# A change to a kernel

A Trainium2 kernel in raw Bass. Each change is traced through the code before it is run; then its result is given, and at the end why.

## The inputs

From the reference program:

~~~python
D_MODEL = 1024
BATCH = 1
SEQ = 256
DEPTH = 2
HEAD_DIM = 64
ROPE_THETA = 10000.0
RMS_EPS = 1e-6
N_BRANCH = 3
A_HEADS = 6
A_WIDTH = A_HEADS * HEAD_DIM
A_BLOCK = 256
A_TOPK = 3
A_QCHUNK = 32
B_HEADS = 6
B_WIDTH = B_HEADS * HEAD_DIM
B_KV_DIM = HEAD_DIM
B_TOPK = 256
B_IDX_HEADS = 4
B_IDX_DIM = HEAD_DIM
B_QCHUNK = 128
C_GROUPS = ((128, 1), (512, 4), (2048, 16))
C_SLOTS = 4
C_HEADS = C_SLOTS * len(C_GROUPS)
C_WIDTH = C_SLOTS * HEAD_DIM
C_BLOCK = 128
IN_SPLITS = (A_WIDTH, A_WIDTH, A_WIDTH, A_WIDTH,
             B_WIDTH, B_KV_DIM, B_KV_DIM, B_WIDTH, B_IDX_HEADS * B_IDX_DIM, B_IDX_DIM, B_IDX_HEADS,
             C_HEADS * HEAD_DIM, C_HEADS * HEAD_DIM, C_HEADS * HEAD_DIM, C_WIDTH,
             N_BRANCH * D_MODEL)
IN_WIDTH = sum(IN_SPLITS)
IN_OFFSETS = tuple(int(o) for o in np.cumsum(IN_SPLITS)[:-1])
CTX_LEN = 256
GRID_W = 64
N_MIXERS = 2
FFN_DIM = 2816
N_FOURIER_GROUPS = 4
FOURIER_GROUP_DIM = D_MODEL // N_FOURIER_GROUPS
N_MOD = 9
def setup_inputs(seed=0):
    out = dict(first_inputs(seed))
    for name, value in second_inputs(seed + 1).items():
        if name != "x":
            out[name + "_2"] = value
    return out
def setup_inputs(seed=0):
    import zlib
    import numpy as np
    out = dict(_drawn_inputs(seed))
    spreads = {}
    factors = {'norm_g': 3.55,
     'final_norm_g': 2.718,
     'ada_b_2': 3.807,
     'norm_g_2': 5.257,
     'final_g_2': 7.962,
     'four_b_2': 55.212}
    for name, (base, spread) in spreads.items():
        noise = np.random.default_rng([zlib.crc32(name.encode()), seed]).standard_normal(out[name].shape)
        drawn = base * np.exp(spread * noise) if base else spread * noise
        out[name] = jnp.asarray(drawn.astype(out[name].dtype))
    for name, factor in factors.items():
        out[name] = (out[name] * factor).astype(out[name].dtype)
    return out
~~~

## The kernel

This version passes the check below. Parts that the changes do not touch are left out, as marked.

~~~python
from contextlib import ExitStack, contextmanager
import numpy as np
import concourse.bass as bass
from concourse import mybir
F32 = mybir.dt.float32
F32R = mybir.dt.float32r
F16 = mybir.dt.float16
BF16 = mybir.dt.bfloat16
ACT = mybir.ActivationFunctionType
ALU = mybir.AluOpType
AX_X = mybir.AxisListType.X
P = 128
D = 1024
KT = D // P
T = 256
TT = T // P
HD = 64
LAYERS = 2
# ... lines 19 to 26 left out
RING = 4
AHEAD = 3
VG, VW = 3, 408
DOWN = (6, 5, 6, 5)
CW = KT * P
LINE = 16
PITCH = CW + 4 * LINE
W8 = ((CW, LINE),) * RING
WIDE = ((CW, 0),) * RING
WV = ((2 * VW, 0),) * RING
# ... lines 37 to 42 stand in the diff
RH = 4
RDV = 512
ADA = 9 * KT
HALF = KT // 2 * P
PAIRS = FT
CLASSIC = 2
NS = PAIRS - CLASSIC
# ... lines 50 to 77 left out
MASK = {("tri", 0): (0, 128), ("d4", 0): (128, 128), ("d16", 0): (256, 128),
# ... lines 79 to 100 left out
UNITS = softmax_units()
# ... lines 102 to 125 left out
SUM_BANK = (7, 6)
# ... lines 127 to 130 left out
SLOT = {s: n for n, s in enumerate(SLOTS)}
BANK_USES = len(SLOTS) // 2
Y_UNITS = (12, 12, 12, 24, 28, 32, 16, 20)
assert len(TAIL) == 2 and len(SLOTS) == MIX + KT and len(SLOTS) % 2 == 0
# ... lines 135 to 141 stand in the diff
class Tally:
    def __init__(self, start=0):
# ... lines 144 to 151 left out
def turns(eng, count, *tallies):
# ... lines 153 to 156 left out
        yield i
    for (t, base, n), (_, k) in zip(kept, tallies):
# ... lines 159 to 165 stand in the diff
            return nc.alloc_sbuf_tensor_at(name, shape, dt, offset=offset)
        def size(shape, dt):
            n = 2 if dt in (F16, BF16) else 4
            for s in shape[1:]:
                n *= s
            return -(-n // 64) * 64
        def keep(name, shape, dt=F32):
            t = at(name, shape, dt, top[0])
            top[0] += size(shape, dt)
            return t
# ... lines 176 to 178 left out
        hh = keep("h_high", [P, KT, 2 * T], F32R)
        sg = at("sg", [P, KT, 2 * T], F32, top[0])
        hl = keep("h_low", [P, KT, 2 * T], F32R)
        raw = keep("raw", [P, RING, CW])
        wh = keep("w_high", [P, RING, PITCH], F32R)
        wl = keep("w_low", [P, RING, PITCH], F32R)
        cols = keep("cols", [P, NCOLS])
        ident = keep("ident", [P, P])
        ones = keep("ones", [P, P])
        identb = keep("identb", [P, P], BF16)
        rope2 = at("rope2", [P, 2, T], F32, top[0])
# ... lines 190 to 193 left out
        gate = keep("gate", [P, LAYERS * 3, KT, 2])
        eps = keep("eps", [P, 1])
        sq_at = top[0]
        sq = keep("sq", [P, 2, 2 * T])
# ... lines 198 to 200 left out
        tn = keep("tn", [P, 2, 2 * T])
        nb = at("norm_buf", [P, 4, 2 * T], F32, top[0] - size([P, 2, 2 * T], F32))
        yr = at("yr", [P, 4, T], F32, top[0])
        hn = keep("hn", [P, 2, 2 * T])
        lg = keep("lg", [P, 8])
# ... lines 206 to 211 stand in the diff
        nmax = keep("nmax", [P, NU])
        rmax = keep("rmax", [P, NU])
        rrec = keep("rrec", [P, NU])
        rs_token = keep("rs_token", [P, TT])
# ... lines 216 to 251 left out
        ada_lent = at("ada_up_lent", [P, 4, 2 * T], F32, h_at)
        ada_kept = at("ada_down", [P, ADA_BUFFERS, 2, T], F32, h_at + 4 * tile)
        ada_up = [ada_own[:, 0, :, :], ada_own[:, 1, :, :], ada_lent[:, 0:2, T:2 * T], ada_lent[:, 2:4, T:2 * T]]
        ada_down = [ada_kept[:, j, :, :] for j in range(ADA_BUFFERS)]
# ... lines 256 to 266 stand in the diff
        gated_both = at("gated", [P, 2 * TT, RH * RDV], F32R, a4.at)
        vr = a4("vr", [P, 2 * TT, RH * RDV])
        sgr = a4("sgr", [P, 2 * KT, T])
        dist = a4("dist", [P, 2, 4, T])
# ... lines 271 to 277 left out
        ps = ctx.enter_context(nc.psum_tensor("ps", [P, 8, 512], F32))
        def sem(name):
            return ctx.enter_context(nc.semaphore(name))
        landed = [sem(f"landed{j}") for j in range(RING)]
# ... lines 282 to 314 left out
        hi_done = sem("hi_done")
        lo_done = sem("lo_done")
        chunk_done = sem("chunk_done")
        emptied_d = sem("emptied_d")
        emptied_a = sem("emptied_a")
        sq_done = sem("sq_done")
# ... lines 321 to 341 left out
        f1_done = sem("f1_done")
# ... lines 343 to 354 stand in the diff
        rs_out = sem("rs_out")
# ... lines 356 to 361 left out
        dve_step = sem("dve_step")
        act_step = sem("act_step")
        pool_step = sem("pool_step")
        half_done = sem("half_done")
        tail_out = sem("tail_out")
# ... lines 367 to 415 left out
        tile_high = sem("act_tile_high")
# ... lines 417 to 422 stand in the diff
        def slot_bank(n):
# ... lines 424 to 436 left out
        later = {}
# ... lines 438 to 444 left out
        def xk(k, halves):
            return x[:, 0:halves, bass.ds(k, 1), :].rearrange("p a k t -> p a (k t)")
        def both(ap, halves):
            return ap.rearrange("p (a t) -> p a t", a=halves)
# ... lines 449 to 452 left out
        def gated_tile(f):
            at_ = RDV * (f // 4) + T * (f % 2)
# ... lines 455 to 459 left out
        def half_slot(t, s):
            lo = LINE + HALF * (s % 2)
            return t[:, s // 2, lo:lo + HALF]
        def raw_half(j, h):
            return raw[:, j, HALF * h:HALF * h + HALF]
# ... lines 465 to 487 left out
        def _(e):
# ... lines 489 to 496 left out
            def load(m0, n, widths, src, first):
                with e.Fori(0, n // RING) as i:
                    for j in range(RING):
                        chunk(m0 + RING * i + j, j, widths, src, first + (i if widths is WD else RING * i + j))
# ... lines 501 to 572 left out
            def ffn(f):
# ... lines 574 to 601 left out
                def down_load(o, j):
                    at_ = sum(w for w, _ in WD[0:j])
                    w = WD[j][0]
                    e.dma_start(raw[:, j, 0:w], wd_d[KT * f + o, :, at_:at_ + w]).then_inc(landed[j], 16)
# ... lines 606 to 617 left out
                for j in range(RING):
                    e.wait_ge(lo_done, d0 + RING + j + 1)
                    down_load(1, j)
                u = FFN_ROWS + ADA_BUFFERS
                for o in range(KT - 1):
                    for j in range(RING):
# ... lines 624 to 627 left out
                        if o + 2 < KT:
                            e.wait_ge(lo_done, d0 + RING * (o + 2) + j + 1)
                            down_load(o + 2, j)
            ffn(0)
            load(later["four"][0], RING, W8, w2_d, 0)
            e.wait_ge(chunk_done, 1 + later["down0"][0] + RING * KT - RING + 1)
# ... lines 634 to 644 stand in the diff
            e.wait_ge(chunk_done, 1 + later["down2"][0] + RING * KT)
            e.dma_start(dist[:, :, :, :], dist_d.rearrange("p (a b t) -> p a b t", a=2, b=4)).then_inc(ret_tables_in, 16)
            e.dma_start(rope2[:, :, :], rope2_d.rearrange("p (a t) -> p a t", a=2)).then_inc(ret_tables_in, 16)
            load(later["rq"][0] + RING, 64 - RING, W8, w2_d, KT + RING)
            ffn(3)
            out_rows = out_d.rearrange("(a p) n -> p a n", p=P)
            for b in range(2):
                for tt, ready in ((0, rows_by_dve), (1, rows_by_act)):
                    part = slice(D // 2 * b, D // 2 * b + D // 2)
                    e.wait_ge(ready, b + 1)
                    e.dma_start(out_rows[:, tt, part], fin[:, tt, part]).then_inc(stored, 16)
            e.wait_ge(stored, 64)
        @block.scalar
        def _(e):
            n_sq, n_scaled, n_shifted = Tally(), Tally(), Tally()
            def split(lap, mm, c, width):
                e.wait_ge(landed[c % RING], 16 * lap + 16)
                if not (isinstance(mm, int) and mm < RING):
# ... lines 663 to 668 stand in the diff
                def turn(i, nxt, j0=0):
                    for j in range(RING):
                        c = j + AHEAD
                        w = widths[c] if c < RING else nxt and nxt[c % RING]
                        if w and j >= j0:
                            split(lap0 + i + c // RING, m0 + RING * i + c, c, w)
                        if empty:
                            empty(i, j)
                whole = n // RING - (after != widths)
                if begun:
                    turn(0, widths, 1)
                if whole - begun:
                    with turns(e, whole - begun) as i:
                        turn(i + 1 if begun else i, widths)
                if after != widths:
                    turn(whole, after)
            def stepped(base, widths, after, first, count, before=None, behind=None):
                m0, _, _, n = base
                for k in range(first, first + count):
                    i, j = divmod(k, RING)
                    c = j + AHEAD
                    w = after if k + AHEAD >= n else widths
                    if before:
                        before(k)
                    split(hybrid_lap(m0) + i + c // RING, m0 + RING * i + c, c, w[c % RING])
                    if behind:
                        behind(k)
# ... lines 696 to 722 left out
            n_relu, n_exp, n_copy, n_std, n_tail = Tally(), Tally(), Tally(), Tally(), Tally()
# ... lines 724 to 731 left out
            def high_tile(k, q, shift, dest, done, keep_plain=False):
# ... lines 733 to 735 left out
                if not keep_plain:
                    e.activation(dest(k, q), ps[:, slot, 0:T], ACT.Identity, bias=shift(k, q)).then_inc(done, 1)
# ... lines 738 to 740 left out
                e.activation(dest(k, q), ps[:, slot, 0:T], ACT.Identity, bias=shift(k, q)).then_inc(done, 1)
            def fourth(base, widths):
                split(base[0] // RING, base[0] + AHEAD, AHEAD, widths[AHEAD])
            def turned_by_act(n):
                b, r = divmod(n, 8)
                g, tt = divmod(r, 2)
                e.wait_ge(f1_done, n + 1)
                e.activation(pq[:, b, tt, g, :], ps[:, n % 4, 0:BINS], ACT.Copy).then_inc(f1_by_act, 1)
            def half_norms(l, jn, dest, done, nxt, widths, second=range(KT), between=lambda k: None, keep_plain=False):
# ... lines 750 to 762 left out
                def rest():
                    high_tile(3, 0, shift, dest, done, keep_plain)
                    tail_square(KT - 1, 1, sq[:, 1, :])
                    high_tile(4, 0, shift, dest, done, keep_plain)
# ... lines 767 to 773 stand in the diff
                        between(k)
                        high_tile(k, 1, shift, dest, done, keep_plain)
                return before_high, behind_high, rest
            for L in range(LAYERS):
# ... lines 778 to 780 left out
                def roots(k):
                    if k != 1:
                        return
                    e.wait_ge(sq_summed, n_sq())
# ... lines 785 to 803 left out
                for c in range(AHEAD, VN + AHEAD):
                    split(lap_of[0] + c // RING, m0 + c, c, WV[0] if c < VN else W8[0])
                    if 0 <= c - TILES_FROM < KT // 2:
                        for k in (2 * (c - TILES_FROM), 2 * (c - TILES_FROM) + 1):
                            e.wait_ge(scaled, n_scaled())
                            e.activation(hh[:, k, 0:T], ps[:, 6 + k % 2, 0:T], ACT.Copy).then_inc(norm_hi, 1)
# ... lines 810 to 1078 left out
            def last_up():
# ... lines 1080 to 1096 left out
                def silu(i, j):
# ... lines 1098 to 1101 left out
                    e.activation(tn[:, j // 2, 0:T], ps[:, j - 1, 0:T], ACT.Silu).then_inc(act_step, 1)
                phase((m0 + UNSCALED, d0 + UNSCALED, None, n - UNSCALED), W8, WD_LAST, silu)
            def down(f, steps, after):
# ... lines 1105 to 1112 left out
                def square(o):
# ... lines 1114 to 1116 left out
                    e.activation(both(ps[:, 3, :], 2), xk(o, 2), ACT.Square).then_inc(tile_squared, 1)
# ... lines 1118 to 1129 left out
                before_high, behind_high, rest = steps
                for j in range(RING):
                    c = j + AHEAD
                    if j == 1:
# ... lines 1134 to 1141 stand in the diff
                for n in ((2, 3, 4), (5,), (6,), (7,))[k] if k < 4 else ():
                    turned_by_act(n)
            up(0, n_split + 2 * KT)
            down(0, half_norms(0, 1, lambda k, q: flat(hf, k, T * q, T), normed, "four", WIDE, range(KT),
# ... lines 1146 to 1163 stand in the diff
                    table_for_sqrt()
# ... lines 1165 to 1171 stand in the diff
            for k in range(2, 4):
                high_tile(k, 0, shift, to_hh, norm_hi, True)
            tail_square(KT - 1, 1, sq[:, 1, :])
# ... lines 1175 to 1290 left out
        def _(e):
# ... lines 1292 to 1300 left out
            def split(mm, c, width):
                e.wait_ge(hi_done, mm + 1)
                w, at_ = width
                e.tensor_tensor(wl[:, c % RING, at_:at_ + w], raw[:, c % RING, 0:w],
                                wh[:, c % RING, at_:at_ + w].bitcast(F32), ALU.subtract).then_inc(lo_done, 1)
            def phase(base, widths, after, extra=None, n_own=(), begun=False):
                m0, n = base[0], base[3]
                def turn(i, nxt, j0=0):
                    for j in range(RING):
                        c = j + AHEAD
                        w = widths[c] if c < RING else nxt and nxt[c % RING]
                        if w and j >= j0:
                            split(m0 + RING * i + c, c, w)
                        if extra:
                            extra(i, j)
                whole = n // RING - (after != widths)
                if begun:
                    turn(0, widths, 1)
                if whole - begun:
                    with turns(e, whole - begun, *n_own) as i:
                        turn(i + 1 if begun else i, widths)
                if after != widths:
                    turn(whole, after)
# ... lines 1324 to 1367 left out
            def strassen_up(f):
# ... lines 1369 to 1447 left out
                e.sem_inc(lo_done, 2 * NS)
# ... lines 1449 to 1454 left out
            def ffn(f, halves, up, down, after):
# ... lines 1456 to 1462 left out
                if f == 3:
                    phase(later["up3"], up, down, act_low, ((n_act, 2),))
                    phase(later["down3"], down, after)
                    return
# ... lines 1467 to 1475 stand in the diff
            phase(later["rk"], WIDE, WIDE)
            phase(later["rv"], WIDE, W8)
            def head_low(h):
                for dv in range(4):
                    f = 4 * h + dv
                    high, low = gated_tile(f)
                    e.wait_ge(rhi, f + 1)
                    e.tensor_tensor(low, yr[:, dv, :], high.bitcast(F32), ALU.subtract).then_inc(rgn, 1)
# ... lines 1484 to 1493 left out
        def _(e):
            step = Tally()
            n_std, n_normed, n_nsplit = Tally(), Tally(), Tally()
            def no_squares(w):
                e.memset(sq[:, 0, 0:w], 0.0).then_inc(dve_step, 1)
                own(1)
            def add_squares(k, halves):
                e.tensor_tensor(both(sq[:, 1, 0:halves * T], halves), xk(k, halves), xk(k, halves), ALU.mult)\
                    .then_inc(dve_step, 1)
                own(1)
                e.tensor_tensor(sq[:, 0, 0:halves * T], sq[:, 0, 0:halves * T], sq[:, 1, 0:halves * T], ALU.add)\
                    .then_inc(dve_step, 1)
                own(1)
            def own(k):
                e.wait_ge(dve_step, step(k))
            def plain_low(L, k):
                e.wait_ge(norm_hi, 4 * KT * L + k + 1)
                e.scalar_tensor_tensor(out=hl[:, k, T:2 * T], in0=xk(k, 1)[:, 0, :], scalar=col("norm_g", L * KT + k),
                                       in1=hh[:, k, T:2 * T].bitcast(F32), op0=ALU.mult, op1=ALU.subtract)\
# ... lines 1513 to 1530 left out
            for b in range(2):
                dest = nb[:, b, :] if b else ps[:, 4, :]
# ... lines 1533 to 1837 left out
                    e.scalar_tensor_tensor(out=hl[:, k, T:2 * T], in0=new, scalar=col("norm_g", (L + 1) * KT + k),
                                           in1=hh[:, k, T:2 * T].bitcast(F32), op0=ALU.mult, op1=ALU.subtract)\
# ... lines 1840 to 2020 left out
            def tail_tile(lj, o, q, bank):
                xs = xk(o, 2)[:, q, :]
                e.scalar_tensor_tensor(out=xs, in0=ps[:, bank, T * q:T * q + T], scalar=gate[:, lj, o:o + 1, q], in1=xs,
                                       op0=ALU.mult, op1=ALU.add).then_inc(tail_out, 1)
                n_tail()
# ... lines 2026 to 2070 left out
            for k in range(KT):
                xs = xk(k, 1)[:, 0, :]
                e.scalar_tensor_tensor(out=xs, in0=xs, scalar=col("final_norm_g", k), in1=rs[:, 0:T], op0=ALU.mult,
                                       op1=ALU.mult).then_inc(dve_step, 1)
            own(KT)
            tail = down(0, 0, [(0, row) for row in range(3, 8)])
            def turned_by_dve(n):
                b, r = divmod(n, 8)
                g, tt = divmod(r, 2)
                e.wait_ge(f1_done, n + 1)
                e.tensor_copy(pq[:, b, tt, g, :], ps[:, n % 4, 0:BINS]).then_inc(f1_by_dve, 1)
# ... lines 2082 to 2098 left out
                    turned_by_dve(8 + k - 3)
            turned_by_dve(14)
# ... lines 2101 to 2171 stand in the diff
            scale_tile(3, 0, gain_of, rs_of[0])
            low_tile(2, 0, shift_of)
# ... lines 2174 to 2231 left out
            a0 = later["rg"][2]
# ... lines 2233 to 2344 left out
        def _(e):
# ... lines 2346 to 2352 left out
            def products(bank, j, tiles, k0, move, lo, n, first, last, ready=None, to=0, line=None):
                mh, ml = move
                if line is None:
                    line = LINE if n == T else 0
                for t in tiles:
                    w = slice(t * P + line, t * P + line + P)
                    k = k0 + t
                    if ready:
                        ready(k)
                    hi, low = mh[:, k, lo:lo + n], ml[:, k, lo:lo + n]
                    e.matmul(ps[:, bank, to:to + n], wh[:, j, w], hi, start=(first and t == tiles[0]), stop=False)
                    e.matmul(ps[:, bank, to:to + n], wh[:, j, w], low, start=False, stop=False)
                    end = e.matmul(ps[:, bank, to:to + n], wl[:, j, w], hi, start=False,
                                   stop=(last and t == tiles[-1]))
                return end
            h = (hh, hl)
            def one(bank, j, t, k, lo, n, first, last, line, to=None):
                w = slice(t * P + line, t * P + line + P)
                to = lo if to is None else to
                out, hi, low = ps[:, bank, to:to + n], hh[:, k, lo:lo + n], hl[:, k, lo:lo + n]
                e.matmul(out, wh[:, j, w], hi, start=first, stop=False)
                e.matmul(out, wh[:, j, w], low, start=False, stop=False)
                return e.matmul(out, wl[:, j, w], hi, start=False, stop=last)
# ... lines 2376 to 2584 left out
            def totals_of_tail(bank, q, *last):
                for _ in last:
                    n_tailsq()
                e.wait_ge(tail_sq, n_tailsq.now)
                total(bank, T, *(b[:, T * q:T * q + T] for b in (sq[:, 0, :],) + last))
# ... lines 2590 to 2758 left out
            e.wait_ge(emptied_d, 4 + later["four"][1] - RING)
            for n in range(16):
                b, r = divmod(n, 8)
                g, tt = divmod(r, 2)
# ... lines 2763 to 2765 left out
                if n == 1:
                    e.wait_ge(tail_out, 1)
                if n == 2:
                    e.wait_ge(tail_out, 2)
                if n - 4 in TURNED_BY_DVE:
                    e.wait_ge(f1_by_dve, TURNED_BY_DVE.index(n - 4) + 1)
                if n - 4 in TURNED_BY_ACT:
                    e.wait_ge(f1_by_act, TURNED_BY_ACT.index(n - 4) + 1)
# ... lines 2774 to 2778 left out
            def turned_ready(n):
                e.wait_ge(f1_by_dve, sum(m <= n for m in TURNED_BY_DVE))
                e.wait_ge(f1_by_act, sum(m <= n for m in TURNED_BY_ACT))
            turned_ready(7)
# ... lines 2783 to 2831 stand in the diff
                elif c == 1:
                    e.wait_ge(emptied_d, 4 + d0 + 6)
                else:
                    e.wait_ge(tail_out, TAILS[0] + 2 + 4)
# ... lines 2836 to 2852 left out
            for c in range(3, KT):
                e.wait_ge(lo_done, RING + m1 + c + 1)
                e.wait_ge(emptied_d, d1 + c + 1 if c > 3 else 4 + d1)
                products(c % RING, c % RING, range(KT), 0, h, 0, T, True, True).then_inc(chunk_done, 1)
            plain(later["rk"], 2 * T, emptied_d, ready=tile_ready)
            m0, d0, a0, _ = later["rv"]
            for g in range(RH):
                for c in range(4):
                    e.wait_ge(lo_done, RING + m0 + 4 * g + c + 1)
# ... lines 2862 to 2865 left out
                    natural(c, c, RDV, rv_bank(g), 2 * TT, c == 0, c == 3).then_inc(chunk_done, 1)
# ... lines 2867 to 2885 left out
            def values(h_):
                e.wait_ge(rs_out, 4 * h_ + 4)
                for dv in range(4):
                    if h_:
                        e.wait_ge(ry_out, 4 * h_ + dv - 3)
                    for jt in range(4):
                        lo = RDV * h_ + P * dv
# ... lines 2893 to 2988 left out
            for o in range(KT):
# ... lines 2990 to 2993 left out
                for tt in range(TT):
                    lo = o % (KT // 2) * P
# ... lines 2996 to 2998 left out
IN_AT = dict(zip(("a_q", "a_k", "a_v", "a_g", "b_q", "b_k", "b_v", "b_g", "i_q", "i_k", "i_w", "c_q", "c_k", "c_v",
                  "c_g", "m_g"), zip(np.cumsum((0,) + IN_SIZES[:-1]).tolist(), IN_SIZES)))
def tiles(w):
    k, n = w.shape
    return w.reshape(k // P, P, n // P, P).transpose(2, 1, 0, 3).reshape(n // P, P, k)
# ... lines 3004 to 3006 left out
def rows(v):
    return v.reshape(-1, P).transpose(1, 0)
def tables():
# ... lines 3010 to 3019 left out
    for (name, qt), (at, n) in MASK.items():
# ... lines 3021 to 3027 left out
    dft = np.concatenate([by_feature, by_token], 1).astype(f32)
# ... lines 3029 to 3033 left out
    rope2 = np.concatenate([np.cos(ang2).T, np.sin(ang2).T], 1).astype(f32)
# ... lines 3035 to 3039 left out
    dist = np.stack([fwd, bwd]).reshape(2, 4, P, T).transpose(2, 0, 1, 3).reshape(P, -1).astype(f32)
    return rope, mask, dft, rope2, dist
def kernel(x, norm_g, w_in, w_br_a, w_br_b, w_br_c, w_out, final_norm_g, c_2, ctx_2, c_ctx_2, ada_w_2, ada_b_2,
           norm_g_2, final_g_2, ffn_w_gate_2, ffn_w_up_2, ffn_w_down_2, four_w_2, four_b_2, ret_w_in_2,
           ret_w_out_2, ret_decay_2):
    import ml_dtypes
    import concourse.bacc as _bacc
    from concourse import mybir as _mybir
    from concourse.bass_utils import run_bass_kernel_spmd as _run
# ... lines 3049 to 3055 stand in the diff
             + [("i_q", h) for h in range(4)] + [("b_k", 0), ("i_k", 0)] + [("c_k", h) for h in range(12)]
             + [("b_q", h) for h in range(6)])
    qk_cols = []
    for g in range(NPOS // 4):
        for half in range(2):
            for name, h in heads[4 * g:4 * g + 4]:
                at = IN_AT[name][0] + HD * h + 32 * half
# ... lines 3063 to 3075 left out
    for l in range(LAYERS):
        for f in range(2):
            both = np.stack([tiles(ffn_w_gate_2[l, f]), tiles(ffn_w_up_2[l, f])], 1)
            wu.append(both.reshape(2 * FT, P, CW))
            wd.append(tiles(ffn_w_down_2[l, f]))
    wu, wd = np.concatenate(wu, 0), np.concatenate(wd, 0)
    ret = ret_w_in_2[0]
# ... lines 3083 to 3094 stand in the diff
        a = np.ascontiguousarray(a)
        arrays[f"in_{name}_dram"] = a
        args.append(nc.dram_tensor(f"in_{name}_dram", a.shape, _mybir.dt.from_np(a.dtype), kind="ExternalInput").ap())
# ... lines 3098 to 3101 left out
~~~

## The check

Each version is built for the chip and then run in the instruction-level simulator with its race detector on. The run must end, and the outputs must be finite and agree with the reference within bounds. A version can fail by a data race, a semaphore race, a deadlock, NaN or inf, wrong values, a read of memory that it has not written, or a refusal by the build. The simulator fills memory that was never written with NaN and refuses most reads of bytes that still belong to an earlier tile.

## Change 1, to the kernel above

~~~diff
--- before.py
+++ after.py
@@ -37,6 +37,8 @@
 WD = tuple((k * P, 0) for k in DOWN)
 WD_LAST = tuple((k * P, LINE) for k in DOWN)
 BINS = T + 1
+EVEN, ODD = T // 2 + 1, T // 2 - 1
+F2_PARTS = ((0, EVEN), (EVEN + 1, ODD))
 TURNED_BY_ACT = (2, 3, 4, 5, 6, 7, 9, 11, 13, 15)
 TURNED_BY_DVE = (0, 1, 8, 10, 12, 14)
 UNSCALED = 2 * RING
@@ -135,7 +137,7 @@
 COLS = {}
 _at = 0
 for _name, _n in (("norm_g", 16), ("final_norm_g", 8), ("norm_g_2", 48), ("final_g_2", 8),
-                  ("four_b", 8), ("ada_b", 144), ("decay", 8)):
+                  ("ada_b", 144), ("decay", 8)):
     COLS[_name] = (_at, _n)
     _at += _n
 NCOLS = _at
@@ -159,7 +161,7 @@
         assert t.n - n == k, (t.n - n, k)
         t.base, t.n = base, n + k * count
 def program(nc, xT_d, cols_d, cond_d, ada_d, w1_d, wv_d, wu_d, wd_d, w2_d, rope_d, mask_d, ident_d, identb_d,
-            dft_d, rope2_d, dist_d, out_d):
+            dft_d, rope2_d, dist_d, mid_d, out_d):
     with ExitStack() as ctx:
         top = [-(-nc.sbuf_base // 64) * 64]
         def at(name, shape, dt, offset):
@@ -206,6 +208,7 @@
         spare = keep("spare", [P, 8])
         top8 = keep("top8", [P, 8])
         shifts = keep("up_shifts", [P, 2, 2])
+        minus_gate = keep("minus_gate", [P, KT, 2])
         late = top[0] + (x_at - top[0]) % 256
         mask = keep("mask", [P, MASKW], BF16)
         rsum = keep("rsum", [P, NU])
@@ -256,11 +259,16 @@
         halves_of_mod = at("halves_of_mod", [P, FFN_ROWS, 2], F32, late + 2 * FT * tile)
         a3 = Area(late)
         hf = a3("hf", [P, KT, 2 * T])
+        a3.at = late
+        four_hi = a3("four_high", [P, 4, 2 * T], F32R)
+        four_lo = a3("four_low", [P, 4, 2 * T], F32R)
         pq = a3("pq", [P, 2, TT, 4, BINS])
-        middle = a3("middle", [P, 2, 2 * T], F32R)
         a3.at = late + size([P, 3 * KT, 2 * T], F32)
         dft = a3("dft", [P, 2, BINS])
         dftn = a3("dftn", [P, TT, 2, T])
+        a3.at = late + 36 * size([P, 2 * T], F32)
+        mid_w = a3("mid_w", [P, D])
+        middle = a3("middle", [P, 2, EVEN])
         a4 = Area(late)
         qT = a4("qT", [P, KT, T])
         kT = a4("kT", [P, KT, 2 * T])
@@ -343,12 +351,13 @@
         f1_by_dve = sem("f1_by_dve")
         f1_by_act = sem("f1_by_act")
         f2_done = sem("f2_done")
-        sine_copied = sem("sine_copied")
-        f2_added = sem("f2_added")
         f2_high = sem("f2_high")
         f2_split = sem("f2_split")
-        middle_split = sem("middle_split")
-        middle_in = sem("middle_in")
+        middle_copied = sem("middle_copied")
+        mid_in = sem("mid_in")
+        four_sum = sem("four_weight_sums")
+        four_squared = sem("four_squared")
+        four_added = sem("four_squares_added")
         decayed = sem("decayed")
         d_ready = sem("d_ready")
         rs_done = sem("rs_done")
@@ -417,6 +426,11 @@
         tile_low_p = sem("act_tile_low_by_pool")
         tile_low_d = sem("act_tile_low_by_dve")
         last_h = ah[:, 0:KT, T:2 * T], al[:, 0:KT, T:2 * T]
+        def four_places(b):
+            return EVEN * b, 2 * EVEN + ODD * b
+        def four_sums(c):
+            k = 2 * (c % RING)
+            return sg[:, k:k + 2, :].rearrange("p a t -> p (a t)")
         def flat(t, k, lo=None, n=None):
             v = t[:, bass.ds(k, 1), :] if lo is None else t[:, bass.ds(k, 1), lo:lo + n]
             return v.rearrange("p a t -> p (a t)")
@@ -634,11 +648,11 @@
             e.dma_start(dft[:, :, :], dft_d[:, 0:2 * BINS].rearrange("p (a t) -> p a t", a=2)).then_inc(tables_in, 16)
             e.dma_start(dftn[:, :, :, :], dft_d[:, 2 * BINS:2 * BINS + 4 * T].rearrange("p (a b t) -> p a b t", a=TT, b=2))\
                 .then_inc(tables_in, 16)
-            load(later["four"][0] + RING, KT - RING, W8, w2_d, RING)
-            e.wait_ge(middle_split, 1)
-            e.wait_ge(f2_split, 8)
-            for part, dest in enumerate((hh, hl)):
-                e.dma_start(dest[0:1, 4:8, :].bitcast(F32), middle[0:4, part:part + 1, :].bitcast(F32)).then_inc(middle_in, 16)
+            e.wait_ge(chunk_done, 1 + later["down0"][0] + RING * KT)
+            e.dma_start(mid_w[0:5, :], mid_d).then_inc(mid_in, 16)
+            for c in range(RING, KT):
+                e.wait_ge(four_sum, c - RING + 1)
+                e.dma_start(raw[:, c % RING, 0:CW], w2_d[c]).then_inc(landed[c % RING], 16)
             ffn(1)
             ffn(2)
             load(later["rq"][0], RING, W8, w2_d, KT)
@@ -663,6 +677,10 @@
                     e.wait_ge(chunk_done, 1 + mm - RING + 1)
                 w, at_ = width
                 e.activation(wh[:, c % RING, at_:at_ + w], raw[:, c % RING, 0:w], ACT.Copy).then_inc(hi_done, 1)
+            def four_split(c):
+                e.wait_ge(four_sum, c + 1)
+                e.wait_ge(chunk_done, 1 + later["four"][0] + c - RING + 1)
+                e.activation(wh[:, c % RING, 0:CW], four_sums(c), ACT.Copy).then_inc(hi_done, 1)
             def phase(base, widths, after, empty=None, begun=False):
                 m0, _, _, n = base
                 lap0 = hybrid_lap(m0)
@@ -767,7 +785,10 @@
                     std(SUM_BANK[1])
                     for k in range(5, KT):
                         high_tile(k, 0, shift, dest, done, keep_plain)
-                    fourth(later[nxt], widths)
+                    if nxt == "four":
+                        four_split(AHEAD)
+                    else:
+                        fourth(later[nxt], widths)
                     if keep_plain:
                         table_for_silu()
                     for k in second:
@@ -1134,8 +1155,11 @@
                         square(KT - 2)
                         e.wait_ge(mod_ready, (9, 14, 19)[f])
                     before_high(j)
-                    split(m0 // RING + n // RING - 1 + c // RING, m0 + n - RING + c, c,
-                          (WD_LAST if c < RING else after)[c % RING])
+                    if f == 0 and c >= RING:
+                        four_split(c - RING)
+                    else:
+                        split(m0 // RING + n // RING - 1 + c // RING, m0 + n - RING + c, c,
+                              (WD_LAST if c < RING else after)[c % RING])
                     behind_high(j)
                 rest()
             def turned_between(k):
@@ -1146,18 +1170,19 @@
                                turned_between), WIDE)
             for n in (9, 11, 13, 15):
                 turned_by_act(n)
-            def sine_out(n):
+            for n in range(8):
+                b, g = divmod(n, 4)
                 e.wait_ge(f2_done, n + 1 + (n >= 4))
-                if n >= 2:
-                    e.wait_ge(f2_added, 2 * n - 2 + 2 * (n >= 6))
-                e.activation(tn[:, n % 2, 0:T], ps[:, 4 + (n + (n >= 4)) % 4, T:2 * T], ACT.Copy).then_inc(sine_copied, 1)
-            sine_out(0)
-            for n in range(8):
-                if n < 7:
-                    sine_out(n + 1)
-                b, g = divmod(n, 4)
-                e.wait_ge(f2_added, 2 * n + 2 + 2 * (n >= 4))
-                e.activation(hh[:, g:g + 5:4, T * b:T * b + T], both(ps[:, 1 + n % 3, :], 2), ACT.Copy).then_inc(f2_high, 1)
+                if n == 4:
+                    e.wait_ge(middle_copied, 1)
+                    e.activation(middle[0:4, :, :], both(ps[0:4, 4, :], 2)[:, :, 0:EVEN], ACT.Copy).then_inc(middle_copied, 1)
+                for (lo, w), to in zip(F2_PARTS, four_places(b)):
+                    e.activation(four_hi[:, g, to:to + w], ps[:, 4 + (n + (n >= 4)) % 4, lo:lo + w], ACT.Copy)                        .then_inc(f2_high, 1)
+            def four_square(o):
+                e.wait_ge(emptied_d, 4 + later["four"][1] + o + 1)
+                if o >= 2:
+                    e.wait_ge(four_added, o - 1)
+                e.activation(both(ps[:, 4 + o % 2, :], 2), xk(o, 2), ACT.Square).then_inc(four_squared, 1)
             shift = mod_shift(0, 6)
             def before_ffn1(k):
                 if k == KT - 1:
@@ -1165,7 +1190,14 @@
                     tail_square(KT - 2, 0, tn[:, 0, :])
                     tail_square(KT - 1, 0, sq[:, 1, :])
                     std(SUM_BANK[0])
-            stepped(later["four"], WIDE, W8, 1, KT - 1, before_ffn1)
+            for k in range(1, RING + 1):
+                four_split(k + AHEAD)
+                four_square(k - 1)
+            for o in (4, 5):
+                split((later["four"][0] + KT) // RING, later["four"][0] + o + RING, o, W8[0])
+                four_square(o)
+            before_ffn1(KT - 1)
+            split((later["four"][0] + KT) // RING, later["four"][0] + KT + 2, 6, W8[0])
             for k in range(2):
                 high_tile(k, 0, shift, to_hh, norm_hi, True)
             tail_square(KT - 2, 1, tn[:, 0, :])
@@ -1467,9 +1499,32 @@
                 strassen_up(f)
                 m0, d0, a0, n = later[f"down{f}"]
                 phase((m0, d0, a0, n - RING), down, WD_LAST)
-                phase((m0 + n - RING, d0, a0, RING), WD_LAST, after)
+                if f == 0:
+                    split(m0 + n - RING + AHEAD, AHEAD, WD_LAST[AHEAD])
+                else:
+                    phase((m0 + n - RING, d0, a0, RING), WD_LAST, after)
+            def four_weights(c):
+                m, j = later["four"][0] + c, c % RING
+                e.wait_ge(landed[j], 16 * (m // RING) + 16)
+                if c >= RING:
+                    e.wait_ge(lo_done, RING + m - RING + 1)
+                both_halves = four_sums(c)
+                e.tensor_tensor(both_halves[:, 0:HALF], raw_half(j, 0), raw_half(j, 1), ALU.add)
+                e.tensor_tensor(both_halves[:, HALF:CW], raw_half(j, 0), raw_half(j, 1), ALU.subtract).then_inc(four_sum, 1)
+            def four_low(c):
+                e.wait_ge(hi_done, later["four"][0] + c + 1)
+                e.tensor_tensor(wl[:, c % RING, 0:CW], four_sums(c), wh[:, c % RING, 0:CW].bitcast(F32), ALU.subtract)\
+                    .then_inc(lo_done, 1)
             ffn(0, 2, WIDE, WD, WIDE)
-            phase(later["four"], WIDE, W8)
+            for c0 in (0, RING):
+                for c in range(c0, c0 + RING):
+                    four_weights(c)
+                for c in range(c0, c0 + RING):
+                    four_low(c)
+                if c0 == 0:
+                    e.memset(middle[0:5, :, :], 1.0).then_inc(middle_copied, 1)
+            for c in range(AHEAD):
+                split(later["up1"][0] + c, c, W8[0])
             ffn(1, 2, WIDE, WD, W8)
             ffn(2, 2, WIDE, WD, W8)
             phase(later["rq"], W8, WIDE)
@@ -2101,71 +2156,69 @@
             n_high(2 * KT)
             n_high0[0] += 2 * KT
             n_normed(2 * KT)
-            def sum_and_difference(n):
-                e.wait_ge(sine_copied, n + 1)
-                cosine, sine = ps[:, 4 + (n + (n >= 4)) % 4, 0:T], tn[:, n % 2, 0:T]
-                e.tensor_tensor(ps[:, 1 + n % 3, 0:T], cosine, sine, ALU.add).then_inc(f2_added, 1)
-                e.tensor_tensor(ps[:, 1 + n % 3, T:2 * T], cosine, sine, ALU.subtract).then_inc(f2_added, 1)
-            def four_low(n):
+            for n in range(8):
                 b, g = divmod(n, 4)
-                e.wait_ge(f2_high, n + 1)
-                e.tensor_tensor(hl[:, g:g + 5:4, T * b:T * b + T], both(ps[:, 1 + n % 3, :], 2),
-                                hh[:, g:g + 5:4, T * b:T * b + T].bitcast(F32), ALU.subtract).then_inc(f2_split, 1)
-            e.wait_ge(f1_by_act, len(TURNED_BY_ACT))
-            e.wait_ge(f1_by_dve, len(TURNED_BY_DVE))
-            for n in range(8):
-                if n == 4:
-                    e.wait_ge(f2_done, 5)
-                    e.tensor_copy(middle[0:4, 0, :], ps[0:4, 4, :]).then_inc(dve_step, 1)
-                    own(1)
-                    e.tensor_tensor(middle[0:4, 1, :], ps[0:4, 4, :], middle[0:4, 0, :].bitcast(F32), ALU.subtract)\
-                        .then_inc(middle_split, 1)
-                    e.wait_ge(middle_split, 1)
-                    e.sem_inc(f2_added, 2)
-                if n >= 3:
-                    e.wait_ge(f2_split, n - 2)
-                sum_and_difference(n)
-                if n:
-                    four_low(n - 1)
-            four_low(7)
-            fb = COLS["four_b"][0]
-            for q in range(2):
-                e.tensor_tensor(spare[:, 0:KT], gate[:, 1, :, q], cols[:, fb:fb + KT], ALU.mult).then_inc(dve_step, 1)
-                own(1)
-                for o in range(KT):
-                    xs = xk(o, 2)[:, q, :]
-                    e.tensor_scalar(xs, xs, spare[:, o:o + 1], None, ALU.add).then_inc(dve_step, 1)
-                own(KT)
+                e.wait_ge(f2_high, 2 * n + 2)
+                for (lo, w), to in zip(F2_PARTS, four_places(b)):
+                    e.tensor_tensor(four_lo[:, g, to:to + w], ps[:, 4 + (n + (n >= 4)) % 4, lo:lo + w],
+                                    four_hi[:, g, to:to + w].bitcast(F32), ALU.subtract).then_inc(f2_split, 1)
+            e.tensor_scalar(minus_gate[:, :, :], gate[:, 1, :, :], -1.0, None, ALU.mult).then_inc(dve_step, 1)
+            own(1)
+            def four_out(o, bank, qs):
+                rising, falling = slice(0, EVEN), slice(EVEN, T)
+                whole = len(qs) == 2
+                for q in qs:
+                    xs, g = xk(o, 2)[:, q, :], gate[:, 1, o:o + 1, q]
+                    lo = EVEN * q if whole else q
+                    even = ps[:, bank, lo:lo + EVEN]
+                    e.scalar_tensor_tensor(out=xs[:, rising], in0=even, scalar=g, in1=xs[:, rising], op0=ALU.mult, op1=ALU.add)\
+                        .then_inc(dve_step, 1)
+                    e.scalar_tensor_tensor(out=xs[:, falling], in0=even[:, ODD:0:-1], scalar=g, in1=xs[:, falling],
+                                           op0=ALU.mult, op1=ALU.add).then_inc(dve_step, 1)
+                for q in qs:
+                    own(2)
+                    xs, g, m = xk(o, 2)[:, q, :], gate[:, 1, o:o + 1, q], minus_gate[:, o:o + 1, q]
+                    lo = 2 * EVEN + ODD * q if whole else EVEN + 1 + q
+                    odd = ps[:, bank, lo:lo + ODD]
+                    e.scalar_tensor_tensor(out=xs[:, 1:EVEN - 1], in0=odd, scalar=g, in1=xs[:, 1:EVEN - 1], op0=ALU.mult,
+                                           op1=ALU.add)
+                    last = e.scalar_tensor_tensor(out=xs[:, falling], in0=odd[:, ::-1], scalar=m, in1=xs[:, falling],
+                                                  op0=ALU.mult, op1=ALU.add)
+                return last
+            def four_sum_squares(o):
+                e.wait_ge(four_squared, o + 1)
+                if o:
+                    e.wait_ge(four_added, o)
+                e.tensor_tensor(sq[:, 0, :], ps[:, 4 + o % 2, :], sq[:, 0, :], ALU.add).then_inc(four_added, 1)
             m0, d0, _, _ = later["four"]
             no_squares(2 * T)
             for o in range(KT - 2):
                 e.wait_ge(chunk_done, 1 + m0 + o + 1)
-                for q in range(2):
-                    xs = xk(o, 2)[:, q, :]
-                    last = e.scalar_tensor_tensor(out=xs, in0=ps[:, o % RING, T * q:T * q + T],
-                                                  scalar=gate[:, 1, o:o + 1, q], in1=xs, op0=ALU.mult, op1=ALU.add)
-                    if q == 0:
-                        last.then_inc(dve_step, 1)
-                        step()
-                last.then_inc(emptied_d, 1)
-                e.wait_ge(emptied_d, 4 + d0 + o + 1)
-                add_squares(o, 2)
+                four_out(o, o % RING, (0, 1)).then_inc(emptied_d, 1)
+                if o:
+                    four_sum_squares(o - 1)
+            four_sum_squares(KT - 3)
+            e.wait_ge(four_added, KT - 2)
             e.sem_inc(sq_done, 1)
+            def four_tail_tile(o, q, bank):
+                four_out(o, bank, (q,)).then_inc(tail_out, 1)
+                n_tail()
             e.wait_ge(half_done, 2)
-            tail_tile(1, KT - 2, 0, 2)
+            four_tail_tile(KT - 2, 0, 2)
             e.wait_ge(half_done, 3)
-            tail_tile(1, KT - 1, 0, 3)
+            four_tail_tile(KT - 1, 0, 3)
             root(SUM_BANK[0])
             def four_tail():
                 e.wait_ge(chunk_done, 1 + m0 + KT)
-                tail_tile(1, KT - 1, 1, 2)
+                four_tail_tile(KT - 1, 1, 2)
                 e.wait_ge(tail_out, n_tail.now)
                 e.sem_inc(emptied_d, 2)
             gain_of, shift_of = mod_gain(2), mod_shift(0, 6)
             scale_tile(0, 0, gain_of, rs_of[0])
             scale_tile(1, 0, gain_of, rs_of[0])
             e.wait_ge(chunk_done, 1 + m0 + KT - 1)
-            tail_tile(1, KT - 2, 1, 0)
+            four_tail_tile(KT - 2, 1, 0)
+            e.wait_ge(lo_done, RING + m0 + KT)
             low_tile(0, 0, shift_of)
             scale_tile(2, 0, gain_of, rs_of[0])
             low_tile(1, 0, shift_of)
@@ -2783,49 +2836,70 @@
             for u, (b, g) in enumerate(((0, 0), (0, 1), (0, 2), (0, 3), (None, None), (1, 0), (1, 1), (1, 2), (1, 3))):
                 if u == 4:
                     turned_ready(15)
-                if u >= 4:
-                    e.wait_ge(f2_added, 2 * u - 6)
+                if u == 8:
+                    e.wait_ge(middle_copied, 2)
+                elif u >= 4:
+                    e.wait_ge(f2_split, 2 * u - 6)
                 bank = ps[:, 4 + u % 4, :]
                 if b is None:
                     for b in range(2):
                         for tt in range(TT):
-                            end = e.matmul(bank[0:4, T * b:T * b + T], pq[:, b, tt, :, T], dftn[:, tt, 0, :], start=(tt == 0),
-                                           stop=(tt == TT - 1))
+                            end = e.matmul(bank[0:4, T * b:T * b + EVEN], pq[:, b, tt, :, T], dftn[:, tt, 0, 0:EVEN],
+                                           start=(tt == 0), stop=(tt == TT - 1))
                 else:
-                    for part in range(2):
+                    for part, lo, n in ((0, 0, EVEN), (1, EVEN, T // 2)):
                         for tt in range(TT):
-                            end = e.matmul(bank[:, T * part:T * part + T], pq[:, b, tt, g, P * part:P * part + P],
-                                           dftn[:, tt, part, :], start=(tt == 0), stop=(tt == TT - 1))
+                            end = e.matmul(bank[:, lo:lo + n], pq[:, b, tt, g, P * part:P * part + P],
+                                           dftn[:, tt, part, 0:n], start=(tt == 0), stop=(tt == TT - 1))
                 end.then_inc(f2_done, 1)
-            def four_ready(k):
-                e.wait_ge(f2_split, 4 + k + 1)
+            def even_sums(bank, o, bs, ready=False):
+                j, at_ = o % RING, (0, EVEN - 1)[bs[0]]
+                n = 2 * EVEN if len(bs) == 2 else EVEN + 1
+                to = ps[:, bank, 0:n]
+                for g in range(4):
+                    if ready:
+                        e.wait_ge(f2_split, 8 + 2 * g + 2)
+                    w = slice(g * P, g * P + P)
+                    hi, low = (t[:, g, at_:at_ + n] for t in (four_hi, four_lo))
+                    e.matmul(to, wh[:, j, w], hi, start=(g == 0), stop=False)
+                    e.matmul(to, wh[:, j, w], low, start=False, stop=False)
+                    e.matmul(to, wl[:, j, w], hi, start=False, stop=False)
+                rest = middle[0:5, :, :].rearrange("p b t -> p (b t)")[:, at_:at_ + n]
+                return e.matmul(to, mid_w[0:5, P * o:P * o + P], rest, start=False, stop=True)
+            def odd_sums(bank, o, bs):
+                j, at_ = o % RING, 2 * EVEN + (0, ODD - 1)[bs[0]]
+                n, lo = (2 * ODD, 2 * EVEN) if len(bs) == 2 else (ODD + 1, EVEN + 1)
+                to = ps[:, bank, lo:lo + n]
+                for g in range(4):
+                    w = slice(HALF + g * P, HALF + g * P + P)
+                    hi, low = (t[:, g, at_:at_ + n] for t in (four_hi, four_lo))
+                    e.matmul(to, wh[:, j, w], hi, start=(g == 0), stop=False)
+                    e.matmul(to, wh[:, j, w], low, start=False, stop=False)
+                    end = e.matmul(to, wl[:, j, w], hi, start=False, stop=(g == 3))
+                return end
             m0, d0, _, n = later["four"]
-            for o in range(2):
+            for o in range(KT - 2):
                 e.wait_ge(lo_done, RING + m0 + o + 1)
                 e.wait_ge(emptied_d, d0 + o + 1)
-                products(o, o, range(4), 0, h, 0, 2 * T, True, False, None if o else four_ready)
-            e.wait_ge(middle_in, 32)
-            for o in range(2):
-                products(o, o, range(4, KT), 0, h, 0, 2 * T, False, True).then_inc(chunk_done, 1)
-            for o in range(2, KT - 2):
-                e.wait_ge(lo_done, RING + m0 + o + 1)
-                e.wait_ge(emptied_d, d0 + o + 1)
-                products(o % RING, o % RING, range(KT), 0, h, 0, 2 * T, True, True).then_inc(chunk_done, 1)
+                if o == 0:
+                    e.wait_ge(mid_in, 16)
+                even_sums(o % RING, o, (0, 1), o == 0)
+                odd_sums(o % RING, o, (0, 1)).then_inc(chunk_done, 1)
             for o in (KT - 2, KT - 1):
                 e.wait_ge(lo_done, RING + m0 + o + 1)
                 e.wait_ge(emptied_d, d0 + o + 1)
-                products(o % RING, o % RING, range(KT), 0, h, 0, T, True, True, None, 0, 0).then_inc(half_done, 1)
+                even_sums(o % RING, o, (0,))
+                odd_sums(o % RING, o, (0,)).then_inc(half_done, 1)
             for o, bank in ((KT - 2, 0), (KT - 1, 2)):
                 if bank == 0:
                     e.wait_ge(emptied_d, 4 + d0 + 5)
                 else:
                     e.wait_ge(tail_out, TAILS[0] + 2 + 1)
-                for t in range(KT):
-                    end = one(bank, o % RING, t, t, T, T, t == 0, t == KT - 1, 0)
-                    if bank == 0 and t == 3:
-                        e.wait_ge(sq_done, n_sq())
-                        totals_of_tail(SUM_BANK[0], 0, tn[:, 0, :], sq[:, 1, :])
-                end.then_inc(chunk_done, 1)
+                even_sums(bank, o, (1,))
+                if bank == 0:
+                    e.wait_ge(sq_done, n_sq())
+                    totals_of_tail(SUM_BANK[0], 0, tn[:, 0, :], sq[:, 1, :])
+                odd_sums(bank, o, (1,)).then_inc(chunk_done, 1)
             def after_four(c):
                 if c == 0:
                     e.wait_ge(tail_out, TAILS[0] + 2 + 3)
@@ -3049,7 +3123,7 @@
     xT = np.concatenate([x[0].transpose(1, 0), ctx_2[0].transpose(1, 0)], 1)
     decay = np.broadcast_to(ret_decay_2.reshape(1, 8), (P, 8))
     cond = np.broadcast_to(np.stack([c_2[0], c_ctx_2])[None], (P, 2, D))
-    cols = np.concatenate([rows(norm_g), rows(final_norm_g), rows(norm_g_2), rows(final_g_2), rows(four_b_2),
+    cols = np.concatenate([rows(norm_g), rows(final_norm_g), rows(norm_g_2), rows(final_g_2),
                            rows(ada_b_2), decay], 1)
     ada = np.concatenate([w.transpose(1, 0).reshape(ADA, P, D) for w in ada_w_2], 0)
     heads = ([("a_q", h) for h in range(6)] + [("a_k", h) for h in range(6)] + [("c_q", h) for h in range(12)]
@@ -3083,12 +3157,16 @@
     ro = tiles(ret_w_out_2[0]).reshape(KT, P, 2, CW).transpose(0, 2, 1, 3).reshape(2 * KT, P, CW)
     mirrored = [P] + list(range(T - 1, P, -1))
     four_rows = [T * g + f for half in (list(range(P)), mirrored) for g in range(D // T) for f in half]
-    w2 = np.concatenate([tiles(four_w_2[0][four_rows]), tiles(ret[:, 0:D]), tiles(ret[:, D:2 * D]),
+    four = four_w_2[0][four_rows].copy()
+    four[D // 2::P] = 0.0
+    mid = np.concatenate([four_w_2[0][P::T], four_b_2[0:1]], 0)
+    w2 = np.concatenate([tiles(four), tiles(ret[:, 0:D]), tiles(ret[:, D:2 * D]),
                          natural_chunks(ret[:, 2 * D:4 * D], RDV), tiles(ret[:, 4 * D:6 * D]), ro], 0)
     rope, mask, dft, rope2, dist = tables()
     given = [("xT", xT), ("cols", cols), ("cond", cond), ("ada", ada), ("w1", w1), ("wv", wv), ("wu", wu), ("wd", wd), ("w2", w2),
              ("rope", rope), ("mask", mask.astype(ml_dtypes.bfloat16)), ("ident", np.eye(P, dtype=np.float32)),
-             ("identb", np.eye(P, dtype=ml_dtypes.bfloat16)), ("dft", dft), ("rope2", rope2), ("dist", dist)]
+             ("identb", np.eye(P, dtype=ml_dtypes.bfloat16)), ("dft", dft), ("rope2", rope2), ("dist", dist),
+             ("mid", mid)]
     nc = _bacc.Bacc("TRN2", target_bir_lowering=False, num_devices=1)
     arrays, args = {}, []
     for name, a in given:
~~~

### Trace

1. The diff, hunk by hunk.
- Constants: `EVEN` 129, `ODD` 127, `F2_PARTS` = ((0,129),(130,127)).
- `COLS` loses `four_b`; `cols` loses the same rows; `program` gains `mid_d`.
- SBUF: `minus_gate` [P,8,2]. `four_high`/`four_low` go at `late`, over `hf`; `mid_w` and `middle` go at tile 36.
- Semaphores: `sine_copied`, `f2_added`, `middle_split`, `middle_in` go; `middle_copied`, `mid_in`, `four_sum`, `four_squared`, `four_added` come.
- Sync queue: loads `mid_w`; chunks 4 to 7 now follow `four_sum`.
- ScalarE: `four_split`, the F2 copies, `four_square`.
- Pool: `four_weights`, `four_low`, the memset of `middle`.
- VectorE: F2 remainders, `four_out`, `four_sum_squares`, tails.
- TensorE: shorter F2 products, `even_sums`, `odd_sums`.
- Host: zeroed rows and `mid`.

2. Arithmetic. With c the cosine and s the sine part, the former products were W_f(c+s) + W_-f(c-s). This equals (W_f+W_-f)c + (W_f-W_-f)s, which `four_weights` prepares. Feature 128 sits at row 0 of each mirrored tile. `four[D // 2::P] = 0.0` clears rows 512, 640, 768 and 896, and `four_w_2[0][P::T]` puts rows 128, 384, 640 and 896 into `mid`. At f=0 the sine is zero, so (W0)c is right. Bias row 4 meets the ones left by `e.memset(middle[0:5, :, :], 1.0)` and enters only the even sum, which serves both directions. That matches the old gate × bias.

3. Mirroring. Is position 129+j fed from t = 127-j? `even[:, ODD:0:-1]` runs indices 127 to 1, 127 items, the width of `falling`. `odd[:, ::-1]` runs index 126 (t=127) down to 0 (t=1), with `minus_gate`. `xs[:, 1:EVEN - 1]` is 127 wide. Positions 0 and 128 get no sine, correctly. A step of -1 is one that the Trainium skill's VectorE page names among unit steps. How the builder slices a negative step is not visible.

4. Columns. F2 puts cosine at 0..128 and sine token 0 at 129; the copy begins at 130 and takes tokens 1..127. `four_places` gives 0 and 258 for b=0, 129 and 385 for b=1, ending at 512. Whole outputs use 258 + 254 = 512 columns, exactly a bank. Single outputs read moving columns 0..129 or 128..257, and 258..385 or 384..511. With q=1 the wanted data starts one column later, which `lo = ... else q` and `EVEN + 1 + q` match.

5. Written bits. Does the `start` of `odd_sums` damage the even group? The PSUM page of the Trainium skill says that it clears bits over the bank, not data. The even group has made its last addition by then, and in the bank 0 tail `totals_of_tail` stands between complete groups on another bank. Closed.

6. F2 banks. u=4 waits `f2_split` 2, which is n=0 on bank 4; u=7 waits 8, n=3 on bank 7. u=8 reuses bank 4 and waits `middle_copied` 2. The memset gives 1, and ScalarE waits for 1, copies and gives 2; at n=4 it has waited `f2_done` 6, past u=4. VectorE waits `f2_high` 2n+2, so the two readers never share a bank at once. The first trip of `even_sums` waits 10, 12, 14, 16, and n=4+g gives 2(5+g). All close. The removed VectorE waits on `f1_by_*` guarded writes to banks 1 to 3 which no longer exist; TensorE keeps `turned_ready(15)` before reusing them.

7. `four_high` over `hf`: the first write follows `f2_done` 1, and every F1 read of `hf` precedes that on TensorE, whose matmuls complete in program order. Closed. `mid_w` at tile 36 lies inside the 44 tiles ending at `halves_of_mod`; its DMA waits for `1 + later["down0"][0] + RING * KT`, all 32 chunks. `middle` is set after `four_low(3)`, whose `hi_done` follows `four_split(3)`, which waits `chunk_done` 1+m0, the end of down0. Closed.

8. Pool and `sg`. `sg` shares the bytes of `hl`. `four_weights(0)` writes it after the last down0 splits, when the printed chain through `hi_done` has passed the up0 products. For c≥4 it waits `lo_done` RING+m-RING+1, the completion of `four_low(c-4)`, which itself followed ScalarE's read. The first later `hl` write printed is `low_tile(0, 0, shift_of)`, now behind `lo_done, RING + m0 + KT`. Whether other areas share these bytes, such as the `ada_lent` area at `h_at`, whose base is in omitted lines, stays undecided.

9. The first add in `four_weights` has no increment. Does `four_sum` cover it? The Trainium skill's GPSIMD page gives each Q7 core its 16 partitions in order, and completion needs all eight cores, so the second operation's completion covers the first. The two write disjoint halves. The un-incremented VectorE operations in `four_out` rest on that engine's FIFO in the same way; they write disjoint columns.

10. VectorE read-after-write. For the whole form four increments are issued, and `own(2)` twice takes two each: the first covers q=0's even writes before its odd reads, the second q=1's. In the single form two increments meet one `own(2)`. `minus_gate` is followed by `own(1)`. Counts close.

11. Ring. ScalarE: `four_split` 0..2 at j=1..3, 3 in `half_norms`, 4..7 at k=1..4, then up1 chunks at c=8, 9 and 10, the same span as `stepped` had. Pool: last down chunk at c=3, all eight four chunks, then three up1 splits. The sync queue refills slot c%4 after `four_sum` c-3, when raw has been read. Each of the eight chunks has its load, high part and low part.

12. Cycle check at the middle. `four_split(5)` needs `four_sum` 6, from a load after `four_sum` 2, and chunk 1 done. `four_square(1)` follows; VectorE at o=2 waits `four_squared` 2. TensorE chunk 4 needs o=0 emptied and `four_low(4)`, neither behind a later square. At the end, split 6 needs chunk KT-2, whose totals need `tail_square`, issued just before. VectorE's new wait for chunk 7's low part is already met, since TensorE passed it in the KT-1 first half. No cycle.

13. Squares. Banks 4 and 5 alternate; o=2 waits `four_added` 1. `sq_done` rises once after `four_added` 6, as the single `n_sq()` expects. `sq[:, 1, :]` is no longer scratch, so the tail square there meets no VectorE use.

14. Operands. The fp32 five-row product closes an fp32 PSUM group with both of its inputs fp32; moving counts of the float32r products are 258, 254, 130 and 128. Pool touches SBUF only. Each VectorE operation has one PSUM tensor. `minus_gate` adds 64 bytes, plus at most a 256-byte shift of `late`.

15. No printed line leads to a failure. The riskiest new access is Pool writing `sg` over `hl`, closed at the far end by `e.wait_ge(lo_done, RING + m0 + KT)` and at the near end by the down0 chain, with hidden uses of that area and negative slicing as the remaining risks. The forecast is a pass.

Verdict before the run: it passes the check (chance of passing: 70 in 100).

### Result

The version passed the check. It also gave the right result on a Trainium2 chip.

## Why change 1 passed

A near version failed with a data race:

~~~text
RaceCondition: Single-core race (core 0)
READ(act_low_101) without proper synchronization with prior op WRITE(middle_128) which is Pool instruction #403, but this READ is only synchronized with Pool instructions through #401.
Prior Instruction I-6360 :  PL Memset out=[dt.float32@middle_128_set:[[258, 5], [1, 258]]] mode=Const constant=1065353216  update:S[middle_copied]++1
Current Instruction I-16861 :  PE Matmult out=[dt.float32@ps_set+512:[[4096, 128], [1, 256]]] in=[dt.float32r@act_low_101_set+8192:[[11264, 128], [1, 256]], dt.float32r@w_high_54_set+2832:[[4352, 128], [1, 128]]] start_tensor_calc=False stop_tensor_calc=False tile_size=(128, 128) tile_position=(0, 0) 
~~~

From that version to this one:

~~~diff
--- before.py
+++ after.py
@@ -1517,5 +1517,4 @@
                     .then_inc(lo_done, 1)
             ffn(0, 2, WIDE, WD, WIDE)
-            e.memset(middle[0:5, :, :], 1.0).then_inc(middle_copied, 1)
             for c0 in (0, RING):
                 for c in range(c0, c0 + RING):
@@ -1523,4 +1522,6 @@
                 for c in range(c0, c0 + RING):
                     four_low(c)
+                if c0 == 0:
+                    e.memset(middle[0:5, :, :], 1.0).then_inc(middle_copied, 1)
             for c in range(AHEAD):
                 split(later["up1"][0] + c, c, W8[0])
~~~

The tightest new access is Pool's `e.memset(middle[0:5, :, :], 1.0)`. `mid_w` starts 36 tiles of 512 fp32 past `late` and fills two, so `middle` starts at tile 38. With 22 high tiles first, that is low tile 16, and the message agrees: the matmul reads `act_low_101_set+8192`, and 8192 = 16 × 512. Its weight offset 2832 is 2 × 1088 + 16 + 5 × 128: slot 2, sixth tile, at `LINE`. By `DOWN` that is k = 6 + 5 + 5 = 16, so it is likely a product of down0's last output.

In the near version the memset directly followed `ffn(0)`. Pool had finished its down0 splits, but nothing there waited for TensorE to finish reading the activations, so ones could replace live values on five partitions.

Here the memset follows `four_low(3)`. That waits `hi_done` of `four_split(3)`, which waits `chunk_done, 1 + later["four"][0] + c - RING + 1`; at c = 3 this is 1 + m0, every down0 chunk. The wait precedes the memset on Pool's queue. The deciding rule comes from the code and the message: bytes that another engine reads may be reused and written only behind a wait that covers their last reader's completion.

The trace in hindsight. The forecast was right. Step 7 decided it: it traces the `middle` memset through `four_low(3)`, `hi_done` and `four_split(3)` to the end of down0, the order the near version lacked. Step 15 ranks `sg` over `hl` as riskier, while the run shown broke on `middle`. Steps 3 and 8 left negative slicing and the omitted base of `ada_lent` open; the passing check settles the builder's acceptance of the slices and shows no race on that area. Step 14 estimated growth only.

To carry over. When a constant fill is placed in a buffer overlaid on a previous phase's operands, check that a wait ahead of it on the filling engine covers the consumer's last read, and not only that engine's own last work for the phase.
